# A change to a kernel

A Trainium2 kernel in raw Bass. Each change is traced through the code before it is run; then its result is given, and at the end why.

## The inputs

From the reference program:

~~~python
D_MODEL = 1024
BATCH = 1
SEQ = 512
DEPTH = 2
N_EVEN = (DEPTH + 1) // 2
N_ODD = DEPTH // 2
MLA_HEADS = 8
MLA_Q_RANK = 384
MLA_KV_RANK = 256
MLA_NOPE = 64
MLA_ROPE = 32
MLA_V = 64
MLA_QK = MLA_NOPE + MLA_ROPE
Q_BLOCK = 128
RET_HEADS = 8
RET_DK = 64
RET_DV = 64
RET_CHUNK = 128
RET_DECAY_BASE = 5.0
GLA_HEADS = 4
GLA_DK = 128
GLA_DV = 256
GLA_GATE_RANK = 16
GLA_TAU = 16.0
GLA_CHUNK = 64
D_FF = 2816
CONV_W = 3
ROPE_THETA = 10000.0
EPS = 1e-6
EVEN_SPLIT = (MLA_Q_RANK, MLA_KV_RANK, MLA_ROPE,
              RET_HEADS * RET_DK, RET_HEADS * RET_DK, RET_HEADS * RET_DV, RET_HEADS * RET_DV)
EVEN_IN = MLA_Q_RANK + MLA_KV_RANK + MLA_ROPE + 2 * RET_HEADS * RET_DK + 2 * RET_HEADS * RET_DV
EVEN_OUT = MLA_HEADS * MLA_V + RET_HEADS * RET_DV
ODD_SPLIT = (GLA_HEADS * GLA_DK, GLA_HEADS * GLA_DK, GLA_HEADS * GLA_DV, GLA_HEADS * GLA_DV,
             GLA_GATE_RANK, GLA_GATE_RANK)
ODD_OUT = GLA_HEADS * GLA_DV
D_MIX = D_MODEL
FOX_HEADS = 8
N_GROUPS = 4
def setup_inputs(seed=0):
    out = dict(first_inputs(seed))
    for name, value in second_inputs(seed + 1).items():
        if name != "x":
            out[name + "_2"] = value
    return out
def setup_inputs(seed=0):
    import zlib
    import numpy as np
    out = dict(_drawn_inputs(seed))
    spreads = {}
    factors = {'mla_q_norm': 8.0,
     'mla_kv_norm': 8.0,
     'mla_q_head_norm': 8.0,
     'mla_k_head_norm': 8.0,
     'ret_out_norm': 13.175,
     'gla_b_gate_fwd': 2.996,
     'gla_b_gate_bwd': 3.142,
     'gla_out_norm': 12.255,
     'ffn_conv_b': 2.75,
     's5_a_re_2': 64.0,
     's5_a_im_2': 31.928,
     's5_log_dt_2': 36.304,
     's5_b_re_2': 45.888,
     's5_b_im_2': 49.872,
     's5_c_re_2': 48.296,
     's5_c_im_2': 51.496,
     's5_b_glu_2': 200.0,
     'mlstm_conv_b_2': 48.455,
     'mlstm_i_bias_2': 64.0,
     'moe_b_group_2': 27.109,
     'moe_b_expert_2': 27.149,
     'ffn_norm': 4.205}
    for name, (base, spread) in spreads.items():
        noise = np.random.default_rng([zlib.crc32(name.encode()), seed]).standard_normal(out[name].shape)
        drawn = base * np.exp(spread * noise) if base else spread * noise
        out[name] = jnp.asarray(drawn.astype(out[name].dtype))
    for name, factor in factors.items():
        out[name] = (out[name] * factor).astype(out[name].dtype)
    return out
~~~

## The kernel

This version passes the check below. Parts that the changes do not touch are left out, as marked.

~~~python
from contextlib import ExitStack
import numpy as np
import concourse.bass as bass
from concourse import mybir
ALU = mybir.AluOpType
ACT = mybir.ActivationFunctionType
F32 = mybir.dt.float32
F16 = mybir.dt.float16
U32 = mybir.dt.uint32
I32 = mybir.dt.int32
AX = mybir.AxisListType.X
S = 512
D = 1024
KT = 8
# ... lines 15 to 24 left out
COL = {}
_n = 0
for _name, _w in (
    ("mix_even", 8), ("q_norm", 3), ("kv_norm", 2), ("qhn", 1), ("khn", 1), ("ret_norm", 4),
    ("th_f", 8), ("th_b", 8), ("mix_odd", 8), ("gb_f", 4), ("gb_b", 4), ("gla_norm", 8),
    ("ffn0", 8), ("ffn1", 8), ("cw0", 66), ("cw1", 66), ("cb0", 22), ("cb1", 22),
    ("lng", 32), ("lnb", 32), ("fox_fb", 1), ("a_re", 16), ("a_im", 16), ("log_dt", 16),
    ("s5_d", 4), ("b_glu", 4), ("mcw", 64), ("mcb", 16), ("ib", 1), ("fb", 1),
    ("mb0", 20), ("mb1", 20), ("inv64", 1), ("inv96", 1), ("eps6", 1), ("eps5", 1),
# ... lines 34 to 36 left out
    _n += _w
NCOL = _n
CST = {}
_n = 0
for _name, _w in (
    ("ident", 128), ("nident", 128), ("ones", 128), ("bd64", 128), ("rot64", 128), ("rot96", 128),
    ("maskn", 128), ("maskt", 128), ("mf", 128), ("mb", 128), ("causal", 128),
    ("oh", 64),
):
    CST[_name] = (_n, _w)
    _n += _w
# ... lines 48 to 58 stand in the diff
class Split:
    def __init__(self, hi, lo, ready, inv, t_inv):
        self.hi, self.lo, self.ready, self.inv, self.t_inv = hi, lo, ready, inv, t_inv
class Queues:
    def __init__(self, sem):
        self.make = sem
        self.q = {k: [] for k in ("pe", "act", "dve", "pool", "sp")}
        self.waited = {k: {} for k in self.q}
        self.last = {k: None for k in self.q}
        self.stage = 0
        self.fresh()
    def fresh(self):
        self.sem = {k: self.make(f"s_{k}{self.stage}") for k in ("pe", "act", "dve", "pool")}
        self.count = {k: 0 for k in self.sem}
        self.stage += 1
    def put(self, k, fn, after, sig=True):
        waits = []
        if k in ("act", "dve", "pool"):
            after = [*after, self.last[k]]
# ... lines 78 to 87 left out
        tok = None
        if sig:
            self.count[k] += 1
            tok = (self.sem[k], self.count[k])
            self.last[k] = tok
        self.q[k].append((waits, fn, (tok[0], 1) if sig else None))
        return tok
    def put_waits(self, k, pair, waits):
        for s, v in pair:
            if self.waited[k].get(id(s), 0) < v:
                self.waited[k][id(s)] = v
                waits.append((s, v))
    def dma(self, k, out, in_, sem, value, after=()):
        waits = []
        for t in after:
            if t is not None and self.waited[k].get(id(t[0]), 0) < t[1]:
                self.waited[k][id(t[0])] = t[1]
                waits.append(t)
        self.q[k].append((waits, lambda e: e.dma_start(out, in_), (sem, 16)))
        return (sem, value)
    def gather(self, out, table, rows, sem, value, *after):
        waits = []
        for t in after:
            if t is not None and self.waited["pool"].get(id(t[0]), 0) < t[1]:
                self.waited["pool"][id(t[0])] = t[1]
                waits.append(t)
        at = bass.IndirectOffsetOnAxis(rows, 0)
        self.q["pool"].append((waits, lambda e: e.indirect_dma_start(out, None, table, at), (sem, 16)))
        return (sem, value)
    def wait_all(self, k, after):
        self.q[k].append((list(after), None, None))
# ... lines 119 to 126 left out
    def tt(self, out, a, b, op, *after, eng="dve"):
        return self.put(eng, lambda e: e.tensor_tensor(out, a, b, op), after)
    def ts(self, out, a, s1, s2, op0, op1, *after, eng="dve"):
        if s2 is None:
            return self.put(eng, lambda e: e.tensor_scalar(out, a, s1, None, op0), after)
        return self.put(eng, lambda e: e.tensor_scalar(out, a, s1, s2, op0, op1), after)
    def stt(self, out, a, s, b, op0, op1, *after):
        return self.put("dve", lambda e: e.scalar_tensor_tensor(out, a, s, b, op0, op1), after)
    def scan(self, out, d0, d1, init, op0, op1, *after):
        return self.put("dve", lambda e: e.tensor_tensor_scan(out, d0, d1, init, op0, op1), after)
# ... lines 137 to 142 left out
    def cp(self, out, a, *after, eng="dve"):
        return self.put(eng, lambda e: e.tensor_copy(out, a), after)
    def cpred(self, out, mask, a, *after):
        return self.put("dve", lambda e: e.copy_predicated(out, mask, a), after)
    def memset(self, out, v, *after, eng="pool"):
        return self.put(eng, lambda e: e.memset(out, v), after)
    def act(self, out, a, f, *after, scale=1.0, bias=0.0, total=None):
        if total is not None:
            return self.put("act", lambda e: e.activation(out, a, f, bias=bias, scale=scale, accum_out=total), after)
        return self.put("act", lambda e: e.activation(out, a, f, bias=bias, scale=scale), after)
    def over_partitions(self, out, a, *after):
        return self.put("pool", lambda e: e.partition_all_reduce(out, a, 128, bass.bass_isa.ReduceOp.add), after)
    def mm(self, out, lhsT, rhs, start, stop, *after, sig=False, loose=False):
        return self.put("pe", lambda e: e.matmul(out, lhsT, rhs, start=start, stop=stop,
                                                 skip_group_check=loose), after, sig)
    def tr(self, out, a, ident, *after, sig=False):
        return self.put("pe", lambda e: e.transpose(out, a, ident), after, sig)
    def group(self, out, pairs, *after, start=True, stop=True, loose=False, each=None):
        t = None
        for i, (w, r) in enumerate(pairs):
            last = i == len(pairs) - 1
# ... lines 164 to 168 left out
class Build:
# ... lines 170 to 176 left out
    def col(self, name, i=0, p0=0, p1=128, n=1):
        a = COL[name][0] + i
        return self.cols[p0:p1, a:a + n]
    def cst(self, name, p=128, a=0, n=None):
        c, w = CST[name]
        n = w if n is None else n
        return self.csts[0:p, c + a:c + a + n]
# ... lines 184 to 186 left out
        self.T = self.sb("T", [128, NT, S])
        self.WK = self.T
        self.H = self.T[:, 42:50, :]
        self.AS = self.sb("AS", [128, 2 * KT, S], F16)
# ... lines 191 to 193 left out
        self.cols = self.sb("cols", [128, NCOL])
# ... lines 195 to 197 left out
        self.PB = [self.ctx.enter_context(nc.psum_tensor(f"PB{i}", [128, S], F32)) for i in range(8)]
# ... lines 199 to 207 left out
        self.fr = [()] * 8
# ... lines 209 to 216 left out
        self.raw_tok, self.raw_free, self.pe_done, self.evac, self.inv_tok = {}, {}, {}, {}, {}
        self.part_tok = {}
        self.at = 0
# ... lines 220 to 276 left out
        for _ in range(n):
# ... lines 278 to 285 left out
    def chunk(self, name, t0, t1, kt, act):
# ... lines 287 to 300 left out
    def side(self, name, out, *after):
        self.n_side += 1
        return self.p.dma("pool", out, self.ins[name], self.sem(f"dv{self.n_side}"), 16, after)
    def flat(self, t0, t1, n, p=128):
        return self.T[0:p, t0:t1, :].rearrange("p a b -> p (a b)")[:, 0:n]
    def barrier(self):
        p = self.p
        now = [p.last[k] for k in ("pe", "act", "dve", "pool") if p.last[k] is not None]
        for k in ("pe", "act", "dve", "pool"):
            p.wait_all(k, now)
        p.fresh()
        self.fr = [()] * 8
    def rstd(self, out, bank, n, eps, rows, *after):
        p = self.p
        t = p.act(out, bank, ACT.Ln, *after, scale=1.0 / n, bias=eps)
        return p.act(out, out, ACT.Exp, t, scale=-0.5)
    def norm_stat(self, src, n, bank, tmp, ready):
        p = self.p
        used = [(), ()]
        for i, a in enumerate(src):
            sq = tmp[i % 2]
# ... lines 322 to 326 left out
        self.fr[bank] = (t,)
# ... lines 328 to 348 left out
    def square_sum(self, i, a, *after):
        return self.p.act(self.junk[:, 0:S], a, ACT.Square, *after, total=self.small[:, 256 + i:257 + i])
# ... lines 351 to 356 left out
    def parts(self, tiles, ready=None, log2n=19, measured=None, after=None):
        p = self.p
        t = measured
        if measured is None:
            for i, a in enumerate(tiles):
                t = self.square_sum(i, a, *(ready[i:i + 1] if ready else ()))
        s, inv, t = self.scale_from(len(tiles), log2n, t)
        hi = [self.AS[:, i, :] for i in range(KT)]
        lo = [self.AS[:, KT + i, :] for i in range(KT)]
        got = []
        for i, a in enumerate(tiles):
            b = p.act(hi[i], a, ACT.Identity, t, after, scale=s)
            got.append(p.stt(lo[i], a, s, hi[i], ALU.mult, ALU.subtract, b))
        return Split(hi, lo, got, inv, t)
# ... lines 371 to 381 left out
    def layernorm(self, row):
        p, X, PB = self.p, self.X, self.PB
# ... lines 384 to 387 left out
        self.fr[0] = (mu,)
# ... lines 389 to 396 left out
        self.fr[1] = (t,)
# ... lines 398 to 400 left out
        self.barrier()
    def project(self, name, first, n_tiles, kt, act, banks, use, begin=None):
        p = self.p
        per = min(4, SLOT // (kt * 128))
        n = 0
        for t0 in range(first, first + n_tiles, per):
            t1 = min(t0 + per, first + n_tiles)
            i, wh, wl, sc, t_sc = self.chunk(name, t0, t1, kt, act)
            extra = begin(t0, t1, sc, t_sc) if begin else None
            t_w = self.part_tok[i]
            evac = []
            for t in range(t0, t1):
                b = banks[n % len(banks)]
                n += 1
                for k in range(kt):
                    w = wh[:, t - t0, k, :]
                    p.mm(self.PB[b][:, :], w, act.hi[k], k == 0, False, t_w, act.ready[k], *(self.fr[b] if k == 0 else ()))
                    p.mm(self.PB[b][:, :], w, act.lo[k], False, False)
                    m = p.mm(self.PB[b][:, :], wl[:, t - t0, k, :], act.hi[k], False, k == kt - 1, sig=k == kt - 1)
                self.pe_done[i] = m
                self.advance(9 if t1 - t0 == 1 else 3)
                self.fr[b] = use(t, b, (m, t_sc), sc, extra)
                evac += self.fr[b]
            self.evac[i] = evac
    def project_rows(self, name, first, n_tiles, act, banks, use):
        p = self.p
        n = 0
        for t0 in range(first, first + n_tiles, 4):
            i, wh, wl, sc, t_sc = self.chunk(name, t0, t0 + 4, KT, act)
            t_w = self.part_tok[i]
            evac = []
            for q in range(4):
                b = banks[n % len(banks)]
                n += 1
                out = self.PB[b][:, :].rearrange("p (a c) -> p a c", a=4)
                c = slice(128 * q, 128 * q + 128)
                for k in range(KT):
                    p.mm(out, act.hi[k][:, c], wh[:, :, k, :], k == 0, False, t_w, act.ready[k],
                         *(self.fr[b] if k == 0 else ()))
                    p.mm(out, act.hi[k][:, c], wl[:, :, k, :], False, False)
                    m = p.mm(out, act.lo[k][:, c], wh[:, :, k, :], False, k == KT - 1, sig=k == KT - 1)
                self.advance(3)
                self.fr[b] = use((t0 - first) // 4, q, b, (m, t_sc), sc)
                evac += self.fr[b]
            self.pe_done[i] = m
            self.evac[i] = evac
    def add_out(self, name, act, kt=KT, banks=(4, 5, 6, 7)):
        p, X = self.p, self.X
        def use(t, b, m, sc, extra):
            return (p.stt(X[:, t, :], self.PB[b][:, :], sc, X[:, t, :], ALU.mult, ALU.add, m),)
        self.project(name, 0, 8, kt, act, banks, use)
# ... lines 452 to 455 left out
    def log_sigmoid(self, z, dst, t1, t2, after):
        p = self.p
        a = p.act(t1, z, ACT.Abs, *after)
        a = p.act(t1, t1, ACT.Exp, a, scale=-1.0)
        a = p.act(t1, t1, ACT.Ln, a, bias=1.0)
        b = p.ts(t2, z, 0.0, None, ALU.min, None, *after)
        return p.tt(dst, t2, t1, ALU.subtract, a, b)
# ... lines 463 to 475 left out
    def even0(self):
        p, X, H, WK, PB = self.p, self.X, self.H, self.WK, self.PB
# ... lines 478 to 519 left out
        self.project("w_in_even", 12, 4, KT, act, (0, 1, 2, 3), rope_tile(rq, tmp[6:8]))
        self.project("w_in_even", 16, 4, KT, act, (0, 1, 2, 3), rope_tile(rk, tmp[6:8]))
# ... lines 522 to 524 left out
        wide = self.AS[:, :, :].rearrange("p a b -> p (a b)").bitcast(F32)
# ... lines 526 to 528 left out
        t_w = (p.dma("pool", wide[:, 0:2304], self.ins["w_uq"], self.sem("dmq"), 16, [t_act]),
# ... lines 530 to 539 left out
        self.barrier()
    def retention_tables(self):
        p, sm = self.p, self.small
# ... lines 543 to 552 left out
        flat, flatn = self.flat(34, 36, 896), self.flat(36, 38, 896)
# ... lines 554 to 559 left out
    def retention(self, rq, rk, rv, tables, ready, sq, t_sq, between):
        p, H, PB = self.p, self.H, self.PB
        lg, flat, flatn, t_tab = tables
# ... lines 563 to 567 left out
        sums, outs = {}, {}
# ... lines 569 to 573 left out
        def score(h, j):
            r0 = 64 * (h % 2)
# ... lines 576 to 585 left out
        def value(h, j):
            r0 = 64 * (h % 2)
# ... lines 588 to 598 left out
        def total(i):
            m = p.mm(PB[6][:, :], self.cst("bd64"), sq, True, True, *sums[i], *self.fr[6], sig=True)
            sums[i] = (m,)
            t = p.act(H[:, i, :], PB[6][:, :], ACT.Copy, m)
            self.fr[6] = (t,)
# ... lines 604 to 633 left out
    def mla(self, cq, ckv, kro, c96, s96, wq, wk, wv, t_w, t_kro, t_cq, t_ckv, ret_logs, ret_finish):
        p, H, WK, PB, sm = self.p, self.H, self.WK, self.PB, self.small
# ... lines 636 to 638 left out
        sq = [WK[:, 26, :], WK[:, 27, :]]
# ... lines 640 to 642 left out
        tr, rc = [WK[:, 16, :], WK[:, 17, :]], [WK[:, 18, :], WK[:, 19, :]]
# ... lines 644 to 650 left out
        t_k = t_one
        s_tok = [(), ()]
        n = [0]
        first = [True, True]
        held = []
        def squares(which, src, rows, lhsT, m):
            s = sq[n[0] % 2]
            t = p.act(s[0:rows, :], src, ACT.Square, m, *s_tok[n[0] % 2])
            held.append((which, s[0:rows, :], lhsT, t, n[0] % 2))
            n[0] += 1
            return t
        def add_up(last=False):
# ... lines 663 to 702 left out
        self.fr[4] = self.fr[5] = (t,)
        t_rs = t
        scale = 96.0 ** -0.5
# ... lines 706 to 752 left out
        def divide(h, m):
# ... lines 754 to 756 left out
            t = p.tt(H[o, h // 2, :], PB[b][o, :], rc[h % 2][o, :], ALU.mult, t)
            self.fr[b] = (t,)
            return t
        def nothing(*_):
# ... lines 761 to 769 left out
        for h in range(8):
# ... lines 771 to 781 left out
            if h > 0 and h % 2 == 0:
                self.square_sum(h // 2 - 1, H[:, h // 2 - 1, :], t)
# ... lines 784 to 792 left out
        return self.square_sum(3, H[:, 3, :], t)
    def ffn(self, layer):
        p, WK, PB = self.p, self.WK, self.PB
# ... lines 796 to 799 left out
        done, sums = [], []
        gate = {}
        def begin(t0, t1, sc, t_sc):
            i, w = t0 // 2, tap[(t0 // 4) % 2]
            c = COL[f"cw{layer}"][0]
            src = self.cols[:, c:c + 3 * FF].rearrange("p (j t) -> p j t", j=3)[:, :, i:i + 2]
            return w, p.ts(w, src, sc, None, ALU.mult, None, t_sc, *self.evac.get(self.at - 3, ()))
        def use(t, b, m, sc, extra):
            i = t // 2
            ps = PB[b]
            if t % 2 == 0:
                c = cv[i % 3]
                w = [extra[0][:, j, i % 2:i % 2 + 1] for j in range(3)]
                a = p.act(c, ps[:, :], ACT.Identity, m, extra[1], *(done[i - 3:i - 2] if i >= 3 else ()), scale=w[1],
                          bias=self.col(f"cb{layer}", i))
                a = p.stt(c[:, 1:S], ps[:, 0:S - 1], w[0], c[:, 1:S], ALU.mult, ALU.add, a)
                a = p.stt(c[:, 0:S - 1], ps[:, 1:S], w[2], c[:, 0:S - 1], ALU.mult, ALU.add, a)
                gate[i] = p.act(c, c, ACT.Silu, a)
                return (a,)
            d = p.stt(hid[i], ps[:, :], sc, cv[i % 3], ALU.mult, ALU.mult, m, gate[i])
            done.append(d)
            sums.append(p.act(self.junk[:, 0:S], hid[i], ACT.Square, d, total=self.small[:, 256 + i:257 + i]))
            return (d,)
        self.project(f"w_up{layer}", 0, 2 * FF, KT, act, (0, 1, 2, 3), use, begin)
        self.add_out(f"w_down{layer}", self.parts_in_place(1, FF, 20, sums[-1]), FF)
# ... lines 825 to 831 stand in the diff
        gv = WK[:, 8:16, :].rearrange("p (q a) b -> p q (a b)", q=4)
        gr = [WK[:, i, :] for i in range(16, 24)]
# ... lines 834 to 927 stand in the diff
            for d in range(2):
# ... lines 929 to 978 stand in the diff
        xs = [X[:, i, :] for i in range(KT)]
        fq = [WK[:, i, :] for i in range(0, 4)]
        fk = [WK[:, i, :] for i in range(4, 8)]
        vaug = WK[:, 8:16, :].rearrange("p a b -> p (a b)").rearrange("p (k h e) -> p k h e", k=4, h=8)
        u = [WK[:, i, :] for i in range(16, 20)]
        c = WK[0:8, 20, :]
        t1, t2, one = WK[0:8, 21, :], WK[0:8, 22, :], WK[0:8, 23, :]
        act = self.parts(xs, measured=t_in)
        t_v1 = p.memset(vaug, 1.0)
        t_one = p.memset(one, 1.0)
        wf = self.flat(33, 34, 64).rearrange("p (k e) -> p k e", k=8)
        tw = self.side("w_fox_f", self.flat(33, 34, 64))
# ... lines 991 to 993 left out
        self.project("w_in_even_2", 0, 4, KT, act, (0, 1, 2, 3),
                     lambda i, b, m, s_, x: (p.act(fq[i], PB[b][:, :], ACT.Identity, m, x, scale=qsc),), begin)
        m = p.group(PB[4][0:8, :], [(wf[:, k, :], xs[k]) for k in range(KT)], tw, *self.fr[4])
        t = p.ts(c, PB[4][0:8, :], self.col("fox_fb", 0, 0, 8), None, ALU.add, None, m)
        self.fr[4] = (t,)
        t = self.log_sigmoid(c, c, t1, t2, (t,))
        t_cum = p.scan(t1, one, c, 0.0, ALU.mult, ALU.add, t, t_one)
        cum = t1
        s5, s5_turn = self.s5_setup()
        self.project("w_in_even_2", 4, 4, KT, act, (0, 1, 2, 3),
                     lambda i, b, m, s_, x: (p.act(fk[i - 4], PB[b][:, :], ACT.Identity, m, scale=s_),))
        def use_v(n, k, b, m, s_):
            v = PB[b][:, :].rearrange("p (h e) -> p h e", h=8)
            t = p.act(vaug[:, k, 0:8:2, 0:64], v[:, 0:8:2, :], ACT.Identity, m, t_v1, scale=s_)
            return (p.act(vaug[:, k, 1:8:2, 64:128], v[:, 1:8:2, :], ACT.Identity, m, t_v1, scale=s_),)
        self.project_rows("w_in_even_2", 8, 4, act, (0, 1, 2, 3), use_v)
        s5_turn()
        self.project("w_in_even_2", 12, 4, KT, act, (0, 1, 2, 3),
                     lambda i, b, m, s_, x: (p.act(u[i - 12], PB[b][:, :], ACT.Identity, m, scale=s_),))
        self.barrier()
        self.fox_s5(fq, fk, vaug, cum, u, s5)
        self.barrier()
        ys = [H[:, 4 + i, :] for i in range(4)]
        for i in range(4):
            p.act(ys[i], ys[i], ACT.Gelu_apprx_tanh)
        for i in range(4):
            t = self.square_sum(i, ys[i])
        act = self.parts(ys, log2n=18, measured=t)
        gate = [WK[:, 20 + i, :] for i in range(4)]
        self.grow()
        def use(i, b, m, s_, extra):
            a = p.act(gate[i], PB[b][:, :], ACT.Sigmoid, m, scale=s_, bias=self.col("b_glu", i))
            t = p.tt(ys[i], ys[i], gate[i], ALU.mult, a, act.ready[3])
            self.square_sum(i, H[:, i, :])
            self.square_sum(4 + i, ys[i], t)
            return (a,)
        self.project("w_glu", 0, 4, 4, act, (0, 1, 2, 3), use)
        t = p.last["act"]
        weights = self.moe_weights(0)
        self.add_out("w_out_even_2", self.parts([H[:, i, :] for i in range(KT)], measured=t, after=self.pe_done[self.at - 1]))
        self.barrier()
        self.layernorm(0)
        return weights
    def s5_setup(self):
        p, WK, PB, sm = self.p, self.WK, self.PB, self.small
        br, bi = (self.flat(38 + i, 39 + i, 512).rearrange("p (s c) -> p s c", s=16) for i in range(2))
        tbr = self.side("s5_br", self.flat(38, 39, 512))
        tbi = self.side("s5_bi", self.flat(39, 40, 512))
        (dt, mag, th, k, r, cs, sn, nre, nim, den, zr, zi, f, t1) = (
            sm[:, 16 * i:16 * i + 16] for i in range(14))
        are, aim = self.col("a_re", n=16), self.col("a_im", n=16)
        M, A, SB = ALU.mult, ALU.add, ALU.subtract
        t = p.act(dt, self.col("log_dt", n=16), ACT.Exp)
        t = p.tt(mag, are, dt, M, t)
        t_mag = p.act(mag, mag, ACT.Exp, t)
# ... lines 1049 to 1051 left out
        t = p.stt(r, k, -C1, th, M, A)
        t = p.stt(r, k, -C2, r, M, A)
        t = p.stt(r, k, -C3, r, M, A)
        t = p.ts(r, r, PI_IN, -PI_IN, ALU.min, ALU.max)
        p.ts(f, r, 1.0 / TWO_PI, None, M, None)
        a = p.act(cs, r, ACT.Abs, t)
        a = p.act(cs, cs, ACT.Sin, a, scale=-1.0, bias=self.col("halfpi"))
# ... lines 1059 to 1074 left out
        v3 = lambda a: a.rearrange("p (s c) -> p s c", s=16)
        bbr, bbi, tx = (WK[:, i, :] for i in (40, 41, 24))
        bbrT, bbiT, T = (WK[:, i, :] for i in (35, 36, 37))
# ... lines 1078 to 1086 left out
        p.cp(T, ti, t, eng="pool")
        def turn():
            for b, src, dst, t in ((5, bbr, bbrT, t_r), (6, bbi, bbiT, t_i)):
                for q in range(4):
                    cc = slice(128 * q, 128 * q + 128)
# ... lines 1092 to 1094 left out
    def fox_s5(self, fq, fk, vaug, cum, u, system):
        p, H, WK, PB, sm = self.p, self.H, self.WK, self.PB, self.small
        M, A, SB = ALU.mult, ALU.add, ALU.subtract
        wide = self.AS[:, :, :].rearrange("p a b -> p (a b)").bitcast(F32).rearrange("p (t s) -> p t s", t=8)
# ... lines 1099 to 1118 left out
        def make(h):
            r0 = 64 * (h % 2)
            j = h % 2
            m = p.mm(PB[CB][:, :], fsel[:, 128 * h:128 * h + 128], cum, True, False, t_fs, *self.fr[CB], sig=True,
                     loose=True)
# ... lines 1124 to 1128 left out
        def score(h, i):
            b = bank()
            n = 128 * i + 128
            p.mm(PB[b][:, 0:n], qT[h % 2][0:97, 128 * i:n], kT[h % 2][0:97, 0:n], True, False, *ready[h], *self.fr[b],
                 loose=True)
# ... lines 1134 to 1142 left out
        def prob(h, i):
            b = bank()
            lo = 128 * i
            p.mm(PB[b][:, lo:S], kT[h % 2][0:97, lo:lo + 128], qT[h % 2][0:97, lo:S], True, False, *ready[h], *self.fr[b],
                 loose=True)
# ... lines 1148 to 1163 left out
        bbrT, bbiT, T, mag, f = system
# ... lines 1165 to 1216 left out
        def add(st):
# ... lines 1218 to 1286 left out
    def moe(self, layer, weights=None):
        p, X, T, PB, sm = self.p, self.X, self.T, self.PB, self.small
        NE, NB = 16, 23
# ... lines 1290 to 1306 left out
        tw = self.side(f"w_route{layer}", T[:, 47, 0:160])
# ... lines 1308 to 1343 left out
        num, tok = ni[:, 0:NE], ni[:, 32:36]
# ... lines 1345 to 1351 left out
        self.fr[7] = (t,)
        def wide(a, n=4):
# ... lines 1354 to 1374 left out
        gv, goh = top(gp)
# ... lines 1376 to 1386 left out
        one = [tile(4, 4, 4, wide=True) for _ in range(2)]
        both = tile(4, 16, wide=True)
# ... lines 1389 to 1394 left out
        flat = both.rearrange("p q e -> p (q e)")
# ... lines 1396 to 1408 left out
        more, end, far, one16 = (tile(16, wide=True) for _ in range(4))
# ... lines 1410 to 1419 left out
        at, over = tile(4, 16, wide=True), tile(4, 16, wide=True)
# ... lines 1421 to 1424 left out
        self.fr[6] = (t,)
        p.tt(at, at, over, A)
        pos, rel = tile(2, 4, wide=True), tile(8, wide=True)
        for a, ps in zip(pairs, (pos[:, 0, :], pos[:, 1, :])):
# ... lines 1429 to 1545 left out
        row = 2 * layer + 1
        lastm = p.last["pe"]
        first, sums = {}, []
# ... lines 1549 to 1584 left out
        self.barrier()
        return Split(hi, lo, got, inv, self.t_gain) if row < 3 else None
    def odd1(self, act):
        p, X, H, WK, PB, sm = self.p, self.X, self.H, self.WK, self.PB, self.small
# ... lines 1589 to 1593 left out
        wg = self.flat(41, 42, 512).rearrange("p (k e) -> p k e", k=8)
        tw = self.side("w_mgate", self.flat(41, 42, 512))
# ... lines 1596 to 1601 left out
        def conv(i, b, m, sc, extra):
            ps, c = PB[b], qk[i]
# ... lines 1604 to 1618 left out
        one = WK[0:8, 40, :]
# ... lines 1620 to 1622 left out
        self.fr[4] = (t, t_i)
# ... lines 1624 to 1634 left out
        self.barrier()
# ... lines 1636 to 1644 left out
        for h in range(8):
            mb = 6 + h % 2
# ... lines 1647 to 1672 left out
        for h in range(8):
            mb = 6 + h % 2
# ... lines 1675 to 1678 left out
        self.barrier()
        weights = self.moe_weights(1)
        self.add_out("w_out_odd_2", self.parts([H[:, i, :] for i in range(KT)], [None] * KT))
        self.barrier()
# ... lines 1683 to 1685 left out
    def finish(self):
# ... lines 1687 to 1691 left out
        with self.nc.Block() as block:
            @block.sync
            def _(e):
                p.run("sp", e)
            @block.tensor
            def _(e):
                p.run("pe", e)
            @block.scalar
            def _(e):
                p.run("act", e)
            @block.vector
            def _(e):
                p.run("dve", e)
            @block.gpsimd
            def _(e):
# ... lines 1707 to 1727 left out
def tiles_of(w, order=None):
    k, n = w.shape
    nt = -(-n // 128)
    out = np.zeros((k, nt * 128), w.dtype)
    out[:, :n] = w
    out = out.reshape(k // 128, 128, nt, 128).transpose(2, 1, 0, 3)
    return np.ascontiguousarray(out if order is None else out[order])
def pair_up(a, b):
    ta, tb = tiles_of(a), tiles_of(b)
# ... lines 1737 to 1740 left out
def constants():
    c = np.zeros((128, NCST), np.float32)
    def at(name):
# ... lines 1744 to 1757 left out
    at("maskn")[:] = np.where(i[None] > i[:, None], np.float32(-1e30), 0)
    at("maskt")[:] = np.where(i[:, None] > i[None], np.float32(-1e30), 0)
    same = i[:, None] // 64 == i[None] // 64
    at("mf")[:] = same & (i[:, None] <= i[None])
    at("mb")[:] = same & (i[:, None] > i[None])
    at("causal")[:] = i[:, None] <= i[None]
    for h in range(8):
        at("oh")[:, 8 * h + h] = 1
# ... lines 1766 to 1774 left out
def layout(**a):
# ... lines 1776 to 1778 left out
    out["xT"] = np.ascontiguousarray(a["x"][0].T)
# ... lines 1780 to 1782 left out
    cols = np.zeros((128, NCOL), f32)
    def put(name, v, i=0):
# ... lines 1785 to 1789 left out
        cols[:, c:c + n] = full.reshape(n, 128).T
# ... lines 1791 to 1796 left out
    for name, v, n in (("th_f", a["ret_theta_fwd"][0], 8), ("th_b", a["ret_theta_bwd"][0], 8)):
        cols[:, COL[name][0]:COL[name][0] + n] = v[None]
    put("mix_odd", a["mix_norm_odd"])
    put("gb_f", a["gla_b_gate_fwd"])
    put("gb_b", a["gla_b_gate_bwd"])
    put("gla_norm", a["gla_out_norm"])
    for l in range(2):
# ... lines 1804 to 1806 left out
        c = COL[f"mb{l}"][0]
        cols[:, c:c + 4] = a["moe_b_group_2"][l][None]
        cols[:, c + 4:c + 20] = a["moe_b_expert_2"][l].reshape(1, 16)
# ... lines 1810 to 1820 left out
    cols[32:40, COL["fb"][0]] = a["mlstm_f_bias_2"][0]
    inv32 = (f32(10000.0) ** (-np.arange(32, dtype=f32) / f32(32))).astype(f32)
    inv16 = (f32(10000.0) ** (-np.arange(16, dtype=f32) / f32(16))).astype(f32)
    cols[:, COL["inv64"][0]] = np.tile(inv32, 4)
    cols[64:96, COL["inv96"][0]] = np.tile(inv16, 2)
    cols[:, COL["eps6"][0]] = 1e-6
    cols[:, COL["eps5"][0]] = 1e-5
    cols[:, COL["halfpi"][0]] = np.pi / 2
    cols[:, COL["one"][0]] = 1
    out["cols"] = cols
    w = a["w_in_even"][0]
    cut = np.cumsum([0, 384, 256, 32, 512, 512, 512, 512])
    cq, ckv, kro, rq, rk, rv, rg = (w[:, cut[i]:cut[i + 1]] for i in range(7))
    out["w_in_even"] = np.concatenate([tiles_of(x) for x in (cq, kro, rv, rg, rq, rk, ckv)])
    out["w_uq"] = np.ascontiguousarray(a["mla_w_uq"][0].reshape(3, 128, 8, 96).transpose(1, 2, 0, 3)).reshape(128, -1)
# ... lines 1836 to 1842 stand in the diff
    out["w_gate"] = g.reshape(32, -1)
    out["w_out_odd"] = tiles_of(a["w_out_odd"][0])
    for l in range(2):
        up = a["ffn_w_up"][l]
        out[f"w_up{l}"] = pair_up(up[:, :2816], up[:, 2816:])
        out[f"w_down{l}"] = tiles_of(a["ffn_w_down"][l])
        wr = np.concatenate([a["moe_w_group_2"][l], a["moe_w_expert_2"][l].transpose(1, 0, 2).reshape(D, 16)], 1)
        out[f"w_route{l}"] = rows_of(wr).reshape(128, -1)
        up = np.concatenate([a["moe_w_gate_2"][l], a["moe_w_up_2"][l]], 2).reshape(16, 8, 128, 512)
        out[f"moe_up{l}"] = np.ascontiguousarray(up.transpose(0, 2, 1, 3)).reshape(16 * 128, 4096)
# ... lines 1853 to 1855 left out
    out["w_in_even_2"] = tiles_of(np.concatenate([w[:, 0:1536], w[:, 1544:2056]], 1))
# ... lines 1857 to 1867 left out
    out["w_glu"] = tiles_of(a["s5_w_glu_2"][0])
    out["w_out_even_2"] = tiles_of(a["even_w_out_2"][0])
    w = a["odd_w_in_2"][0]
    out["w_in_odd_2"] = tiles_of(w[:, :4096])
# ... lines 1872 to 1875 left out
    out["w_out_odd_2"] = tiles_of(a["odd_w_out_2"][0])
    return out
def kernel(**inputs):
# ... lines 1879 to 1887 left out
    return np.ascontiguousarray(r.results[0]["outT"].T)[None]
~~~

## The check

Each version is built for the chip and then run in the instruction-level simulator with its race detector on. The run must end, and the outputs must be finite and agree with the reference within bounds. A version can fail by a data race, a semaphore race, a deadlock, NaN or inf, wrong values, a read of memory that it has not written, or a refusal by the build. The simulator fills memory that was never written with NaN and refuses most reads of bytes that still belong to an earlier tile.

## Change 1, to the kernel above

~~~diff
--- before.py
+++ after.py
@@ -48,11 +48,11 @@
 NCST = _n
 WEIGHTS = (
     ("w_in_even", 22, 8), ("w_out_even", 8, 8), ("w_up0", 44, 8), ("w_down0", 8, 22),
-    ("w_in_odd", 25, 8), ("w_out_odd", 8, 8), ("w_up1", 44, 8), ("w_down1", 8, 22),
+    ("w_odd_qk", 8, 8), ("w_odd_a", 1, 8), ("w_odd_v", 16, 8), ("w_out_odd", 8, 8), ("w_up1", 44, 8), ("w_down1", 8, 22),
     ("w_in_even_2", 16, 8), ("w_glu", 4, 4), ("w_out_even_2", 8, 8), ("w_in_odd_2", 32, 8), ("w_out_odd_2", 8, 8),
 )
 PHASE_OF = {
-    "even0": ("w_in_even", "w_out_even"), "ffn0": ("w_up0", "w_down0"), "odd0": ("w_in_odd", "w_out_odd"),
+    "even0": ("w_in_even", "w_out_even"), "ffn0": ("w_up0", "w_down0"), "odd0": ("w_odd_qk", "w_odd_a", "w_odd_v", "w_out_odd"),
     "ffn1": ("w_up1", "w_down1"), "even1": ("w_in_even_2", "w_glu", "w_out_even_2"),
     "moe0": (), "odd1": ("w_in_odd_2", "w_out_odd_2"), "moe1": (),
 }
@@ -825,7 +825,6 @@
         self.barrier()
     def odd0(self):
         p, X, H, WK, PB, sm = self.p, self.X, self.H, self.WK, self.PB, self.small
-        hs = [H[:, i, :] for i in range(KT)]
         act = self.normed("mix_odd", 2, [WK[:, 36 + i, :] for i in range(3)])
         gq = [WK[:, i, :] for i in range(0, 4)]
         gk = [WK[:, i, :] for i in range(4, 8)]
@@ -834,94 +833,155 @@
         ga = WK[:, 24, :]
         sc = 128.0 ** -0.5
         qsc = [self.sc[:, 42:43]]
+        T = [WK[:, i, :] for i in range(25, 40)]
+        wide = self.AS[:, :, :].rearrange("p a b -> p (a b)").bitcast(F32).rearrange("p (t s) -> p t s", t=8)
+        wg = self.flat(40, 42, 1024, 32)
+        tw = self.side("w_gate", wg)
+        wg = wg.rearrange("p (d n) -> p d n", d=2)
         def begin(t0, t1, sc_, t_sc):
             return p.ts(qsc[0], sc_, sc, None, ALU.mult, None, t_sc)
-        self.project("w_in_odd", 0, 4, KT, act, (0, 1, 2, 3),
+        self.project("w_odd_qk", 0, 4, KT, act, (0, 1, 2, 3),
                      lambda i, b, m, s_, x: (p.act(gq[i], PB[b][:, :], ACT.Identity, m, x, scale=qsc[0]),), begin)
-        self.project("w_in_odd", 4, 4, KT, act, (0, 1, 2, 3),
+        self.project("w_odd_qk", 4, 4, KT, act, (0, 1, 2, 3),
                      lambda i, b, m, s_, x: (p.act(gk[i - 4], PB[b][:, :], ACT.Identity, m, scale=s_),))
-        self.project_rows("w_in_odd", 8, 8, act, (0, 1, 2, 3),
+        self.project("w_odd_a", 0, 1, KT, act, (0,),
+                     lambda i, b, m, s_, x: (p.act(ga, PB[b][:, :], ACT.Identity, m, scale=s_),))
+        t_ga = p.last["act"]
+        self.project_rows("w_odd_v", 0, 8, act, (0, 1, 2, 3),
                           lambda n, q, b, m, s_: (p.act(gv[:, q, 512 * n:512 * n + 512], PB[b][:, :], ACT.Identity, m,
                                                         scale=s_),))
-        self.project("w_in_odd", 16, 8, KT, act, (0, 1, 2, 3),
-                     lambda i, b, m, s_, x: (p.act(gr[i - 16], PB[b][:, :], ACT.Silu, m, scale=s_),))
-        self.project("w_in_odd", 24, 1, KT, act, (0,),
-                     lambda i, b, m, s_, x: (p.act(ga, PB[b][:, :], ACT.Identity, m, scale=s_),))
-        self.barrier()
-        wide = self.AS[:, :, :].rearrange("p a b -> p (a b)").bitcast(F32)[0:32, 0:1024]
-        tw = self.side("w_gate", wide)
-        wg = wide.rearrange("p (d n) -> p d n", d=2)
-        T = [WK[:, i, :] for i in range(25, 42)]
-        at = T[0:2]
-        chunk = T[2:4]
+        t_gv = p.last["act"]
+        ax, bb, qc = T[0:2], T[2:4], T[4:6]
+        at = [T[6:8], [wide[:, i, :] for i in (0, 1)]]
+        qb = [T[8:10], [wide[:, i, :] for i in (2, 3)]]
+        kc = [T[10:12], [wide[:, i, :] for i in (4, 5)]]
+        chunk, rr = T[12:14], T[14]
+        sst = [[wide[:, 6 + d, 256 * i:256 * i + 256] for i in range(2)] for d in range(2)]
+        dec = [[sm[:, 16 * e + 8 * d:16 * e + 8 * d + 8] for d in range(2)] for e in range(2)]
+        mask = [self.cst("mf").bitcast(U32), self.cst("mb").bitcast(U32)]
+        v3 = lambda a: a.rearrange("p (c t) -> p c t", t=64)
         for d in range(2):
-            p.memset(at[d], 0.0)
+            p.memset(at[0][d], 0.0)
             t = p.memset(chunk[d], 1.0)
             edge = 0 if d == 0 else 63
             t_c = p.memset(chunk[d][:, edge:S:64], 0.0, t)
-        ax, bb = T[4], T[5]
-        qc, kc, kd, qb = T[6], T[7], T[8], T[9:11]
-        kdn = T[11:13]
-        sst = [[T[13 + d][:, 256 * i:256 * i + 256] for i in range(2)] for d in range(2)]
-        sq, rr = T[15], T[16]
-        dec = [sm[:, 8 * d:8 * d + 8] for d in range(2)]
-        mask = [self.cst("mf").bitcast(U32), self.cst("mb").bitcast(U32)]
-        v3 = lambda a: a.rearrange("p (c t) -> p c t", t=64)
-        tail = ()
-        at_read = [(), ()]
-        kdn_read = [(), ()]
-        qb_read = [(), ()]
-        s_read = [(), ()]
-        kc_read = ()
-        kd_read = ()
-        for h in range(4):
-            heads = []
-            for d in range(2):
-                m = p.mm(PB[0][:, :], wg[:, d, 128 * h:128 * h + 128], ga[0:32, :], True, True, tw, *self.fr[0],
+        none = [(), ()]
+        bb_read, qc_read = list(none), list(none)
+        at_read, qb_read, kdn_read = ([list(none), list(none)] for _ in range(3))
+        done = {}
+        ZB, AB, TB, NB, SB_ = 4, 0, 1, 2, 5
+        obank = lambda h: (3, 4) if h % 2 == 0 else (6, 7)
+        def gates(h, zb, ab, tb):
+            e = h % 2
+            tok = [{}, {}]
+            D2 = range(2)
+            for d in D2:
+                k = tok[d]
+                m = p.mm(PB[zb][:, :], wg[:, d, 128 * h:128 * h + 128], ga[0:32, :], True, True, tw, t_ga, *self.fr[zb],
                          sig=True)
-                bias = self.col("gb_f" if d == 0 else "gb_b", h)
-                z = p.ts(bb, PB[0][:, :], bias, None, ALU.add, None, m)
-                self.fr[0] = (z,)
-                t = self.log_sigmoid(bb, bb, ax, qc, (z, *kc_read))
+                z = p.ts(bb[d], PB[zb][:, :], self.col("gb_f" if d == 0 else "gb_b", h), None, ALU.add, None, m, *bb_read[d])
+                self.fr[zb] = (z,)
+                k["min"] = p.ts(qc[d], bb[d], 0.0, None, ALU.min, None, *qc_read[d])
+                p.act(ax[d], bb[d], ACT.Abs, z)
+                p.act(ax[d], ax[d], ACT.Exp, scale=-1.0)
+            yield
+            for d in D2:
+                tok[d]["ln"] = p.act(ax[d], ax[d], ACT.Ln, bias=1.0)
+            yield
+            for d in D2:
+                k = tok[d]
+                p.tt(bb[d], qc[d], ax[d], ALU.subtract, k["ln"])
                 if d == 0:
-                    t = p.scan(ax, chunk[0], bb, 0.0, ALU.mult, ALU.add, t, t_c)
+                    k["b"] = p.scan(ax[d], chunk[0], bb[d], 0.0, ALU.mult, ALU.add, t_c)
                 else:
-                    t = p.scan(ax[:, ::-1], chunk[1][:, ::-1], bb[:, ::-1], 0.0, ALU.mult, ALU.add, t, t_c)
-                b3 = v3(ax)
-                mid, last = (32, 63) if d == 0 else (31, 0)
-                t_b = t
-                t = p.tt(v3(bb), b3, b3[:, :, mid:mid + 1].to_broadcast([128, 8, 64]), ALU.subtract, t_b)
-                a = p.act(qc, bb, ACT.Exp, t, scale=1.0 / 16)
-                a2 = p.act(kc, bb, ACT.Exp, t, scale=-1.0 / 16, *())
-                t_q = p.tt(qc, qc, gq[h], ALU.mult, a)
-                t_k = p.tt(kc, kc, gk[h], ALU.mult, a2)
-                a = p.act(qb[d], ax, ACT.Exp, t_b, *qb_read[d], scale=1.0 / 16)
-                t_qb = p.tt(qb[d], qb[d], gq[h], ALU.mult, a)
-                t = p.tt(v3(bb), b3[:, :, last:last + 1].to_broadcast([128, 8, 64]), b3, ALU.subtract, a2)
-                a = p.act(kd, bb, ACT.Exp, t, *kd_read, scale=1.0 / 16)
-                t_kd = p.tt(kd, kd, gk[h], ALU.mult, a)
-                t_dec = p.act(dec[d], b3[:, :, last:last + 1].rearrange("p c o -> p (c o)"), ACT.Exp, t_b, *s_read[d],
-                              scale=1.0 / 16)
+                    k["b"] = p.scan(ax[d][:, ::-1], chunk[1][:, ::-1], bb[d][:, ::-1], 0.0, ALU.mult, ALU.add, t_c)
+                mid = 32 if d == 0 else 31
+                b3 = v3(ax[d])
+                k["mid"] = p.tt(v3(bb[d]), b3, b3[:, :, mid:mid + 1].to_broadcast([128, 8, 64]), ALU.subtract)
+            yield
+            for d in D2:
+                k = tok[d]
+                b3 = v3(ax[d])
+                last = 63 if d == 0 else 0
+                k["q"] = p.act(qc[d], bb[d], ACT.Exp, k["mid"], scale=1.0 / 16)
+                k["k"] = p.act(kc[e][d], bb[d], ACT.Exp, *kdn_read[e][d], scale=-1.0 / 16)
+                k["qb"] = p.act(qb[e][d], ax[d], ACT.Exp, *qb_read[e][d], scale=1.0 / 16)
+                k["dec"] = p.act(dec[e][d], b3[:, :, last:last + 1].rearrange("p c o -> p (c o)"), ACT.Exp, scale=1.0 / 16)
+            yield
+            for d in D2:
+                k = tok[d]
+                b3 = v3(ax[d])
+                last = 63 if d == 0 else 0
+                k["far"] = p.tt(v3(bb[d]), b3[:, :, last:last + 1].to_broadcast([128, 8, 64]), b3, ALU.subtract, k["k"])
+                k["q"] = p.tt(qc[d], qc[d], gq[h], ALU.mult, k["q"])
+                k["k"] = p.tt(kc[e][d], kc[e][d], gk[h], ALU.mult)
+                k["kd"] = p.act(bb[d], bb[d], ACT.Exp, k["far"], scale=1.0 / 16)
+            yield
+            for d in D2:
+                k = tok[d]
+                k["kd"] = p.tt(bb[d], bb[d], gk[h], ALU.mult, k["kd"])
+                k["qb"] = p.tt(qb[e][d], qb[e][d], gq[h], ALU.mult, k["qb"])
                 for q in range(4):
                     c = slice(128 * q, 128 * q + 128)
-                    m = p.mm(PB[1][:, c], kc[:, c], qc[:, c], True, True, t_q, t_k, *(self.fr[1] if q == 0 else ()),
-                             sig=q == 3)
-                kc_read = (m,)
-                t_at = p.cpred(at[d].rearrange("p (q j) -> p q j", q=4),
-                               mask[d].unsqueeze(1).to_broadcast([128, 4, 128]),
-                               PB[1][:, :].rearrange("p (q j) -> p q j", q=4), m, *at_read[d])
-                self.fr[1] = (t_at,)
+                    m = p.mm(PB[ab][:, c], kc[e][d][:, c], qc[d][:, c], True, True, k["q"], k["k"],
+                             *(self.fr[ab] if q == 0 else ()), sig=q == 3)
+                qc_read[d] = (m,)
+                k["at"] = p.cpred(at[e][d].rearrange("p (q j) -> p q j", q=4),
+                                  mask[d].unsqueeze(1).to_broadcast([128, 4, 128]),
+                                  PB[ab][:, :].rearrange("p (q j) -> p q j", q=4), m, t_c, *at_read[e][d])
+                self.fr[ab] = (k["at"],)
+            yield
+            for d in D2:
+                k = tok[d]
                 for q in range(4):
                     c = slice(128 * q, 128 * q + 128)
-                    m = p.tr(PB[2][:, c], kd[:, c], self.cst("ident"), t_kd, *(self.fr[2] if q == 0 else ()),
+                    m = p.tr(PB[tb][:, c], bb[d][:, c], self.cst("ident"), k["kd"], *(self.fr[tb] if q == 0 else ()),
                              sig=q == 3)
-                kd_read = (m,)
-                t_kn = p.act(kdn[d], PB[2][:, :], ACT.Copy, m, *kdn_read[d])
-                self.fr[2] = (t_kn,)
-                heads.append((t_qb, t_dec, t_at, t_kn))
+                bb_read[d] = (m,)
+                k["kdn"] = p.act(kc[e][d], PB[tb][:, :], ACT.Copy, m)
+                self.fr[tb] = (k["kdn"],)
+            done[h] = tok
+            yield
+        g = gates(0, ZB, 5, 6)
+        t_ones = t_c
+        def use_r(i, b, m, s_, x):
+            t = p.act(gr[i - 8], PB[b][:, :], ACT.Silu, m, scale=s_)
+            next(g, None)
+            return (t,)
+        self.project("w_odd_v", 8, 8, KT, act, (0, 1, 2, 3), use_r)
+        m_act = self.pe_done[self.at - 1]
+        next(g, None)
+        for d in range(2):
+            t_c = p.memset(at[1][d], 0.0, m_act)
+        finals = {}
+        def squares(h):
+            for e, b in enumerate(obank(h)):
+                finals[h, e] = p.act(H[:, 2 * h + e, :], PB[b][:, :], ACT.Square, finals[h])
+        def total(h):
+            for e in range(2):
+                m = p.mm(PB[NB][:, :], self.cst("ones"), H[:, 2 * h + e, :], e == 0, e == 1, finals[h, e],
+                         *(self.fr[NB] if e == 0 else ()), sig=True)
+            finals[h] = m
+        def scaled(h):
+            t = self.rstd(rr, PB[NB][:, :], 256, self.col("eps6"), 128, finals[h])
+            self.fr[NB] = (t,)
+            for e, b in enumerate(obank(h)):
+                i = 2 * h + e
+                x = p.stt(H[:, i, :], PB[b][:, :], self.col("gla_norm", i), rr, ALU.mult, ALU.mult, t)
+                self.fr[b] = (x,)
+                finals[h, e] = p.tt(H[:, i, :], H[:, i, :], gr[i], ALU.mult)
+        def head_sum(h):
+            for e in range(2):
+                t = self.square_sum(2 * h + e, H[:, 2 * h + e, :], finals[h, e])
+            return t
+        for h in range(4):
+            e_ = h % 2
+            tok = done[h]
+            banks = obank(h)
             first = [True, True]
             def out(e, cols, w, r, *after, sig=False):
-                m = p.mm(PB[3 + e][:, cols], w, r, first[e], False, *after, *(self.fr[3 + e] if first[e] else ()),
+                b = banks[e]
+                m = p.mm(PB[b][:, cols], w, r, first[e], False, *after, *(self.fr[b] if first[e] else ()),
                          sig=sig, loose=True)
                 first[e] = False
                 return m
@@ -929,50 +989,51 @@
                 for q in range(4):
                     for e in range(2):
                         c = slice(128 * q, 128 * q + 128)
-                        m = out(e, c, gv[:, q, 256 * h + 128 * e:256 * h + 128 * e + 128], at[d][:, c], heads[d][2],
-                                sig=True)
-                at_read[d] = (m,)
+                        m = out(e, c, gv[:, q, 256 * h + 128 * e:256 * h + 128 * e + 128], at[e_][d][:, c], tok[d]["at"],
+                                t_gv, sig=True)
+                at_read[e_][d] = (m,)
             t_s = [None, None]
             m_in = [None, None]
+            g = gates(h + 1, AB, AB, TB) if h < 3 else iter(())
+            fr_s = [self.fr[SB_], self.fr[SB_]]
             for n in range(8):
                 for d in range(2):
-                    t_qb, t_dec, t_at, t_kn = heads[d]
+                    k = tok[d]
                     c = n if d == 0 else 7 - n
                     cc = slice(64 * c, 64 * c + 64)
                     prev, new = sst[d][(n + 1) % 2], sst[d][n % 2]
-                    if n > 0:
-                        for e in range(2):
-                            m_in[d] = out(e, cc, prev[:, 128 * e:128 * e + 128], qb[d][:, cc], t_s[d], t_qb, sig=True)
+                    ps = PB[SB_][:, 256 * d:256 * d + 256]
                     if n < 7:
                         r0 = 64 * (c % 2)
                         q = c // 2
-                        b = 5 + d
-                        m = p.mm(PB[b][:, 0:256], kdn[d][r0:r0 + 64, 128 * q:128 * q + 128],
-                                 gv[r0:r0 + 64, q, 256 * h:256 * h + 256], True, True, t_kn, *self.fr[b], sig=True)
-                        kdn_read[d] = (m,)
+                        m = p.mm(ps, kc[e_][d][r0:r0 + 64, 128 * q:128 * q + 128],
+                                 gv[r0:r0 + 64, q, 256 * h:256 * h + 256], True, True, k["kdn"], *fr_s[d], sig=True, loose=True)
+                        kdn_read[e_][d] = (m,)
+                    if n > 0:
+                        for e in range(2):
+                            m_in[d] = out(e, cc, prev[:, 128 * e:128 * e + 128], qb[e_][d][:, cc], t_s[d], k["qb"], sig=True)
+                    if n < 7:
                         if n == 0:
-                            t_s[d] = p.cp(new, PB[b][:, 0:256], m, *qb_read[d])
+                            t_s[d] = p.cp(new, ps, m, *qb_read[1 - e_][d], m_act)
                         else:
-                            t_s[d] = p.stt(new, prev, dec[d][:, c:c + 1], PB[b][:, 0:256], ALU.mult, ALU.add, m, t_dec,
-                                           t_s[d])
-                            s_read[d] = (t_s[d],)
-                        self.fr[b] = (t_s[d],)
-            qb_read = [(m_in[0],), (m_in[1],)]
-            last = m_in[1]
-            for e in range(2):
-                t = p.act(sq, PB[3 + e][:, :], ACT.Square, last, *tail)
-                m2 = p.mm(PB[7][:, :], self.cst("ones"), sq, e == 0, e == 1, t, *(self.fr[7] if e == 0 else ()),
-                          sig=True)
-                tail = (m2,)
-            t = self.rstd(rr, PB[7][:, :], 256, self.col("eps6"), 128, m2)
-            self.fr[7] = (t,)
-            for e in range(2):
-                i = 2 * h + e
-                x = p.stt(H[:, i, :], PB[3 + e][:, :], self.col("gla_norm", i), rr, ALU.mult, ALU.mult, t)
-                self.fr[3 + e] = (x,)
-                p.tt(H[:, i, :], H[:, i, :], gr[i], ALU.mult, x)
-        self.barrier()
-        self.add_out("w_out_odd", self.parts(hs, [None] * KT))
+                            t_s[d] = p.stt(new, prev, dec[e_][d][:, c:c + 1], ps, ALU.mult, ALU.add, m, k["dec"], *was[d])
+                        fr_s[d] = (t_s[d],)
+                was = [(m_in[0],), (m_in[1],)]
+                next(g, None)
+                if h > 0 and n == 1:
+                    total(h - 1)
+                if h > 0 and n == 2:
+                    scaled(h - 1)
+                if h > 0 and n == 5:
+                    head_sum(h - 1)
+            self.fr[SB_] = (fr_s[0][0], fr_s[1][0])
+            qb_read[e_] = [(m_in[0],), (m_in[1],)]
+            finals[h] = m_in[1]
+            squares(h)
+        total(3)
+        scaled(3)
+        t = head_sum(3)
+        self.add_out("w_out_odd", self.parts([H[:, i, :] for i in range(KT)], measured=t, after=finals[3]))
         self.barrier()
     def even1(self, t_in=None):
         p, X, H, WK, PB, sm = self.p, self.X, self.H, self.WK, self.PB, self.small
@@ -1836,7 +1897,8 @@
     kv = a["mla_w_ukv"][0].reshape(2, 128, 8, 2, 64).transpose(1, 3, 0, 2, 4)
     out["w_ukv"] = np.ascontiguousarray(kv).reshape(128, -1)
     out["w_out_even"] = tiles_of(a["w_out_even"][0])
-    out["w_in_odd"] = tiles_of(a["w_in_odd"][0])
+    w = a["w_in_odd"][0]
+    out["w_odd_qk"], out["w_odd_v"], out["w_odd_a"] = (tiles_of(x) for x in (w[:, :1024], w[:, 1024:3072], w[:, 3072:]))
     g = np.zeros((32, 2, 512), f32)
     g[0:16, 0] = a["gla_w_gate_fwd"][0]
     g[16:32, 1] = a["gla_w_gate_bwd"][0]
~~~

### Trace

1. Hunks in order.
- WEIGHTS and PHASE_OF: `w_in_odd` (25 tiles) becomes `w_odd_qk` (8), `w_odd_a` (1) and `w_odd_v` (16).
- `odd0` head: `hs` goes. `T` is WK 25 to 39, `wide` views AS as eight f32 tiles, and `wg` moves to tiles 40 and 41.
- Projections: `ga` comes before `gv`, and the barrier after the projections is gone.
- Scratch is doubled by head parity: `at`, `qb`, `kc`, `dec`. `sst` moves to wide 6 and 7.
- `gates` is a generator in seven parts, on banks 4/5/6 for head 0 and 0/0/1 later. Output banks alternate (3,4) and (6,7); the norm uses bank 2.
- State loop: both directions share bank 5, 256 columns each, with tokens `fr_s`. `total`, `scaled` and `head_sum` run one head late.
- Tail: no barrier before `add_out`. `layout`: three slices of `w`.

2. Weights. `w[:, :1024]`, `w[:, 1024:3072]` and `w[:, 3072:]` go to qk, v and a, the order of the assigned names. Tiles are 8, 16 and 1 (32 columns padded to 128), matching WEIGHTS. Uses run qk, a, v, `w_out_odd`, as in PHASE_OF. `project_rows` at first 0 gives n = 0, 1, and `gr[i - 8]` gets i = 8 to 15. The indices agree.

3. Is `done[0]` set before head 0? `gates` has seven yields, and the seventh follows `done[h] = tok`. `use_r` runs eight times, so it is set; each head loop also calls `next(g, None)` eight times. `t_c` is rebound to the `at[1]` memsets, and `gates` reads it when it runs, so gates(1) waits on the later pool token. The masks lie over zeroed tiles.

4. Can AS be overwritten while it still holds the activation? `at[1]` memsets take `m_act`, the last projection matmul. The first `sst` copy takes `m_act` too. `kc[1]` and `qb[1]` have empty read lists at first, but their Exp waits `k["mid"]`, which follows `z`, which waits a PE matmul queued after `m_act`. The Trainium skill's TensorE page says matmuls complete in program order. The reuse is ordered.

5. Is the pool memset of `chunk` (WK 37, 38) ordered after `normed`, whose temporaries are WK 36 to 38? The memset names no token but the last pool one. The lines of `normed`, `scale_from` and the weight chunks that would show the pool's waits are left out, so nothing is concluded here.

6. Gate hazards, d = 0. `z` writes `bb` after `bb_read`; `min` writes `qc` after `qc_read`. `far` overwrites `bb` after `k["k"]`, the later of the two Exps reading it. `kc` is read by the score matmuls, then replaced by the Copy that waits the later transposes. `dec[e]` names no reader, but its Exp follows `mid`, a vector instruction queued behind head h-2's `stt` instructions, and `put` adds the last vector token to each. These close.

7. State buffers. At n = 1, `new` is `sst[d][1]`, `prev` is `sst[d][0]`, and `was` holds None entries for head 0, which `put` already receives in `self.last`. At n = 4, `new` is slot 0, read by PE as `prev` at n = 3; `was` holds that `m_in`. At n = 7 there is only a read. The next head's n = 0 copy into slot 0 waits `qb_read[1 - e_][d]`, the n = 7 read. No slot is overwritten early.

8. Output banks. Head 0 uses 3 and 4, head 1 uses 6 and 7. `fr[3]` is renewed by `scaled(0)` at n = 2 of head 1, before head 2 uses bank 3. `squares` waits the last output matmul; `scaled` waits the norm matmuls, which waited the squares. `rr` is rewritten only after PE work that waited vector tokens later than its old readers. Each of these banks has one engine at a time.

9. Bank 5 in the state loop. `ps = PB[SB_][:, 256 * d:256 * d + 256]`: 256 f32 are 1024 bytes, so d = 0 and d = 1 are halves of one 2 KiB bank. Does start on one half harm the other? Each product is a single matmul with start and stop, so clearing the bank's bits loses no sum.

10. Are engines kept apart on bank 5? At head 0, n = 0, d = 0: the matmul writes columns 0:256, token m0; `p.cp(new, ps, m, ...)` on the vector engine reads them after m0. Then d = 1: the matmul writes columns 256:512 and waits `*fr_s[1]`, still `self.fr[5]` from before the loop, and `k["kdn"]`, from gates(0). Neither is the d = 0 copy. No PE output matmul stands between, because n > 0 is false. So the PE write and the vector read share bank 5 on all 128 partitions, with no wait between them.

11. A middle trip, n = 3. The d = 0 matmul waits `fr_s[0]`, the d = 0 update of n = 2, while the d = 1 update of n = 2 may still read columns 256:512. The d = 0 output matmuls come after that state matmul, so their waits come too late. At n = 6 the same holds; n = 7 issues no state matmul. The replaced code used `b = 5 + d`, separate banks, with `self.fr[b]` guarding each.

12. Does disjointness of columns close it? The Trainium skill's PSUM page says two engines on one bank and quadrant collide even at disjoint columns, that hardware does not arbitrate, and that reads can return wrong data. Both accesses span all four quadrants. Nothing printed closes this place.

13. Tail. `parts` takes `t` from `head_sum(3)` and `after=finals[3]`, the last norm matmul, behind every PE read of AS; vector writes to `sst` precede the `finals[3, e]` instructions that `t` follows. The removed barrier is covered there.

14. Weighing. The `chunk` memset is undecided on hidden lines. The shared state bank is unordered from the first trip of head 0 and recurs on the trips through n = 6; stored values would be right if the accesses never met. Forecast: the race check reports a PSUM bank conflict between a state matmul and the vector read of the other half. The remaining doubt is whether the check works by bank or by bytes.

Verdict before the run: it fails with a data race (chance of passing: 42 in 100).

### Result

The version failed with a data race.

~~~text
PsumBankConflict: PSUM bank conflict (core 0): PE WRITE(PB5) and the earlier PE WRITE(PB5) both use PSUM bank 5, partitions 0-31, and nothing orders them: the earlier instruction is PE instruction #3269 and engine PE is only synchronized with PE instructions through #3252. PSUM collision: two Tensor Engine matmuls from different row tiles (stationary operands at SBUF partitions 0 and 64, tiling mode 64x128) write the same PSUM bank quadrant (partitions 0-127 and 0-127) without ordering. The PE array runs different row tiles of one tiling mode concurrently; on trn2 this is NRT error 1004 (PSUM_COLLISION) at 4 or more fp32 columns per matmul and silently wrong sums at 1-2 columns.
Prior Instruction I-4172 :  PE Matmult out=[dt.float32@PB5_set:[[512, 128], [1, 256]]] in=[dt.float32@T_set+4096:[[25600, 64], [1, 256]], dt.float32@T_set+17920:[[25600, 64], [1, 128]]] start_tensor_calc=True stop_tensor_calc=True tile_size=(64, 128) tile_position=(0, 0)  update:S[s_pe2]++1
Current Instruction I-4173 :  PE Matmult out=[dt.float32@PB5_set+256:[[512, 128], [1, 256]]] in=[dt.float32@T_set+1645568:[[25600, 64], [1, 256]], dt.float32@T_set+1657216:[[25600, 64], [1, 128]]] start_tensor_calc=True stop_tensor_calc=True tile_size=(64, 128) tile_position=(64, 0)  update:S[s_pe2]++1
~~~

## Trying a fix

The message names two matmuls, not the matmul and vector read of step 10. I-4172 writes `PB5_set` from `T_set+4096` and `T_set+17920` (512 * 35, `kc[0][0]`), tile_position (0, 0). I-4173 writes `PB5_set+256` from partition 64 of `kc[0][1]`, q = 3, tile_position (64, 0). This is head 0, n = 0: c is 0, then 7, so `r0` is 0, then 64. The shared `ps`, which replaced `b = 5 + d`, puts both row tiles in bank 5, while `*fr_s[d]` guards only its own half. A repair can make each state matmul wait for both directions' last vector reads; each read waits for its matmul, so this orders the writes too, and closes steps 10 and 11. Every other bank has an assigned use in the head loop. No other printed bank of this change receives 64-row tiles.

~~~diff
--- before.py
+++ after.py
@@ -1008,5 +1008,6 @@
                         q = c // 2
                         m = p.mm(ps, kc[e_][d][r0:r0 + 64, 128 * q:128 * q + 128],
-                                 gv[r0:r0 + 64, q, 256 * h:256 * h + 256], True, True, k["kdn"], *fr_s[d], sig=True, loose=True)
+                                 gv[r0:r0 + 64, q, 256 * h:256 * h + 256], True, True, k["kdn"], *fr_s[0], *fr_s[1],
+                                 sig=True, loose=True)
                         kdn_read[e_][d] = (m,)
                     if n > 0:
~~~

At n = 0 the d = 1 matmul now waits for the d = 0 copy, which waited for the d = 0 matmul. On later trips each state matmul waits for the other half's update as well, so matmuls and vector reads alternate on bank 5. Every added token belongs to an earlier queued instruction whose waits are also earlier, so no cycle arises. The remaining risk is a later fault hidden by this one, such as the removed barrier before `add_out`. Chance of passing: 84 in 100.

The patched version passed the check.

The pass confirms that waiting for both halves' tokens removes the reported conflict and shows no second fault; the version was not run on a chip. The patch cures the fault, because the two products and their vector reads now alternate on bank 5. It gives up overlap between one direction's state matmul and the other direction's read. No run tested the wait between the two matmuls apart from the wait against reads. The printed code shows no other place to mend.

## Why change 1 failed

The rule comes from the message and agrees with the Trainium skill's PSUM page: TensorE writes from different row tiles of one tiling mode into one bank and quadrant need ordering that the hardware does not supply. Since `c = n if d == 0 else 7 - n`, the two directions differ in parity on every trip. Separate banks protected these lines before. A chip would be harmed: the page measures error 1004 from 4 columns, and these write 256.

The trace in hindsight. The verdict was right, but by another pair. Step 10 found the shared bank and the missing wait, yet paired the second matmul with the vector copy. Step 9 asked only about cleared bits and never took up row tiles. Step 14's "a state matmul and the vector read of the other half" is not what was reported. That pair is likely real by the PSUM page, but was not run alone; the patched version orders it too. Step 11's "At n = 6 the same holds" is false for heads 0 to 2: the sixth `gates` part makes PE wait `k["at"]`, queued after both n = 5 updates. It holds for head 3. Step 5 rested on left-out lines; the patched version's pass raises no fault there.

To carry over. When a change packs matmuls into one PSUM bank and quadrant, compare the tiling modes and the start partitions of their stationary operands: contractions from rows 0 and 64 in one tiling mode are different row tiles and need ordering or separate banks, even at disjoint columns.
